# A change to a kernel

A Trainium2 kernel in Tile. Each change is traced through the code before it is run; then its result is given, and at the end why.

## The inputs

From the reference program:

~~~python
D_MODEL = 1024
BATCH = 1
SEQ = 512
DEPTH = 1
GRID_W = 64
CTX_LEN = 256
MIX_WIDTH = D_MODEL
POOL_WIDTH = MIX_WIDTH // 2
N_POOL_GROUPS = 4
POOL_GROUP_DIM = POOL_WIDTH // N_POOL_GROUPS
POOL_WINDOWS = (2, 4, 8, 16)
ATTN_WIDTH = MIX_WIDTH - POOL_WIDTH
N_HEADS = 8
HEAD_DIM = ATTN_WIDTH // N_HEADS
NA_KH = 8
NA_KW = 16
NA_QB = 16
NA_KB = 32
NA_NCB = GRID_W // NA_QB
D_FF = 4 * D_MODEL
N_MOD = 6
EPS = 1e-6
N_MEM = 256
MLA_HEADS = 4
QK_NOPE = 128
QK_ROPE = 64
QK_HEAD = QK_NOPE + QK_ROPE
V_HEAD = 128
Q_LORA = 384
KV_LORA = 256
ROPE_THETA = 10000.0
Q_BLOCK = 128
HG_HEADS = 4
HG_DK = 128
HG_DV = 128
HG_CHUNK = 64
MEM_HEADS = 4
MEM_HEAD_DIM = 128
MLA_WIDTH = MLA_HEADS * V_HEAD
HG_KWIDTH = HG_HEADS * HG_DK
HG_WIDTH = HG_HEADS * HG_DV
MEM_WIDTH = MEM_HEADS * MEM_HEAD_DIM
MIX_WIDTH_2 = MLA_WIDTH + HG_WIDTH + MEM_WIDTH
D_FF_2 = -(-8 * D_MODEL // (3 * 256)) * 256
IN_WIDTH = Q_LORA + KV_LORA + QK_ROPE + 2 * HG_KWIDTH + 2 * HG_WIDTH + MEM_WIDTH
def setup_inputs(seed=0):
    out = dict(first_inputs(seed))
    for name, value in second_inputs(seed + 1).items():
        if name != "x":
            out[name + "_2"] = value
    return out
def setup_inputs(seed=0):
    import zlib
    import numpy as np
    out = dict(_drawn_inputs(seed))
    spreads = {}
    factors = {'rpb': 8.0,
     'q_a_norm_2': 3.98,
     'mla_q_norm_2': 4.108,
     'mla_k_norm_2': 4.073,
     'hg_lb_logits_2': 8.0,
     'hg_out_norm_2': 4.307,
     'mem_q_norm_2': 3.57,
     'mla_out_norm_2': 3.622,
     'mem_out_norm_2': 3.83,
     'norm_ffn_2': 2.766}
    for name, (base, spread) in spreads.items():
        noise = np.random.default_rng([zlib.crc32(name.encode()), seed]).standard_normal(out[name].shape)
        drawn = base * np.exp(spread * noise) if base else spread * noise
        out[name] = __import__('jax').numpy.asarray(drawn.astype(out[name].dtype))
    for name, factor in factors.items():
        out[name] = (out[name] * factor).astype(out[name].dtype)
    return out
~~~

## The kernel

This version passes the check below. Parts that the changes do not touch are left out, as marked.

~~~python
import math
import numpy as np
import concourse.bass as bass
import concourse.tile as tile
from concourse import mybir
F = mybir.dt.float32
R = mybir.dt.float32r
I32 = mybir.dt.int32
U8 = mybir.dt.uint8
AF = mybir.ActivationFunctionType
ALU = mybir.AluOpType
AX = mybir.AxisListType
PSUM = bass.MemoryType.PSUM
EPS = 1e-6
T = 512
NEG = -1e30
TWO_PI = 2.0 * math.pi
GAINS = (
    ("b_mod", 48), ("g_pre_mix", 8), ("g_post_mix", 8), ("g_pre_mlp", 8), ("g_post_mlp", 8),
    ("pool_scale", 4), ("norm_mix_2", 8), ("norm_mem_2", 8), ("q_a_norm_2", 3),
    ("kv_a_norm_2", 2), ("mla_q_norm_2", 2), ("mla_k_norm_2", 2), ("hg_lb_logits_2", 8),
    ("hg_out_norm_2", 4), ("mem_q_norm_2", 1), ("mem_k_norm_2", 1), ("mla_out_norm_2", 4),
    ("mem_out_norm_2", 4), ("norm_ffn_2", 8), ("cc", 16),
)
GOFF = {}
_o = 0
for _n, _w in GAINS:
    GOFF[_n] = (_o, _w)
    _o += _w
NG = _o
POOL_WINDOWS = (2, 4, 8, 16)
HG_LEVELS = (1, 2, 4, 8, 16, 32, 64, 128, 256)
CONSTS = (
    ("ident", 128), ("ones", 3), ("swap", 128), ("causal", 128), ("invf", 1), ("sgn", 1),
    ("pool_edge", 64), ("eye32", 32),
)
COFF = {}
_o = 0
for _n, _w in CONSTS:
    COFF[_n] = (_o, _w)
    _o += _w
NC = _o
def split_const(value, bits, parts):
    out, rest = [], value
    for _ in range(parts - 1):
        e = math.floor(math.log2(abs(rest))) - (bits - 1)
        p = round(rest / 2.0**e) * 2.0**e
        out.append(p)
        rest -= p
    out.append(rest)
    return out
class Builder:
    def __init__(self, tc, a):
        self.tc, self.nc, self.a = tc, tc.nc, a
        self.uid = 0
    def name(self, s):
        self.uid += 1
        return f"{s}_{self.uid}"
    def sf(self, s="f"):
        n = self.name(s)
        return self.gen.tile([128, 512], F, tag="t", name=n)
    def sr(self, s="r"):
        n = self.name(s)
        return self.gen.tile([128, 512], R, tag="t", name=n)
    def small(self, w, s="s", dtype=F):
        n = self.name(s)
        if s in ("v", "i", "y", "t", "lm", "le", "ld", "lz", "e", "m", "nm", "mx", "ss", "rs"):
            return self.sm.tile([128, w], dtype, tag="tmp", name=n, bufs=16)
        return self.sm.tile([128, w], dtype, tag=s, name=n)
    def big(self, w, s="big"):
        n = self.name(s)
        return self.bigp.tile([128, 1664], F, tag="big", name=n)[:, :w]
    def bank(self, s="ps"):
        n = self.name(s)
        return self.psa.tile([128, 512], F, tag="a", name=n)
    def stat_bank(self, s="st"):
        n = self.name(s)
        return self.psb.tile([128, 512], F, tag="b", name=n)
    def g(self, n):
        o, w = GOFF[n]
        return self.gv[:, o:o + w]
    def c(self, n):
        o, w = COFF[n]
        return self.cv[:, o:o + w]
    def load_raw(self, src, n):
        nm = self.name("raw")
        raw = self.wraw.tile([128, 1024], F, tag="raw", name=nm)
        self.nc.sync.dma_start(raw[:, :n], src)
        return raw
    def weights(self, src, n):
        nc = self.nc
        raw = self.load_raw(src, n)
        nm = self.name("w")
        hi = self.wsp.tile([128, 1024], R, tag="whi", name=nm + "h")
        lo = self.wsp.tile([128, 1024], R, tag="wlo", name=nm + "l")
        nc.scalar.copy(hi[:, :n], raw[:, :n])
        nc.vector.tensor_tensor(out=lo[:, :n], in0=raw[:, :n], in1=hi[:, :n].bitcast(F), op=ALU.subtract)
        return hi, lo
    def mm3(self, out, wh, wl, xh, xl, first, last):
        t = self.nc.tensor
        t.matmul(out, wh, xh, start=first, stop=False)
        t.matmul(out, wh, xl, start=False, stop=False)
        t.matmul(out, wl, xh, start=False, stop=last)
    def split(self, src, hi, lo, scale=None):
        nc = self.nc
        if scale is None:
            nc.scalar.copy(hi, src)
            nc.vector.tensor_tensor(out=lo, in0=src, in1=hi.bitcast(F), op=ALU.subtract)
        else:
            nc.scalar.activation(hi, src, AF.Copy if not hasattr(scale, "tensor") else AF.Identity, scale=scale)
            nc.vector.scalar_tensor_tensor(out=lo, in0=src, scalar=scale, in1=hi.bitcast(F), op0=ALU.mult, op1=ALU.subtract)
    def stats_mm(self, col0, bank, sq, n_tok, first, last, sel=0, first_bank=True):
        for tt in range(n_tok // 128):
            self.nc.tensor.matmul(
                bank[:, col0 + tt:col0 + tt + 1], sq[:, tt * 128:(tt + 1) * 128],
                self.c("ones")[:, sel:sel + 1], start=first and first_bank and tt == 0, stop=last, skip_group_check=True)
    def rsqrt(self, ss, w, dim):
        nc = self.nc
        v = self.small(w, "v")
        nc.vector.tensor_scalar(v, ss, 1.0 / dim, EPS, ALU.mult, ALU.add)
        i1 = self.small(w, "i", I32)
        nc.vector.tensor_single_scalar(i1, v.bitcast(I32), 1, ALU.logical_shift_right)
        y = self.small(w, "y")
        nc.vector.tensor_scalar(y.bitcast(I32), i1, -1.0, float(0x5F3759DF), ALU.mult, ALU.add)
        for it in range(3):
            t1 = self.small(w, "t")
            nc.vector.scalar_tensor_tensor(out=t1, in0=y, scalar=-0.5, in1=y, op0=ALU.mult, op1=ALU.mult)
            t2 = self.small(w, "t")
            nc.vector.tensor_tensor(out=t2, in0=t1, in1=v, op=ALU.mult)
            y2 = self.small(w, "yo" if it == 2 else "y")
            nc.vector.scalar_tensor_tensor(out=y2, in0=t2, scalar=1.5, in1=y, op0=ALU.add, op1=ALU.mult)
            y = y2
        return y
    def bcast(self, y, col0, n_tok):
        b = self.stat_bank("R")
        for tt in range(n_tok // 128):
            self.nc.tensor.matmul(b[:, tt * 128:(tt + 1) * 128],
                                  y[:, col0 + tt:col0 + tt + 1].to_broadcast([128, 128]),
                                  self.c("ident"), start=True, stop=True)
        return b
    def norm_rows(self, xs, n_tok, dim):
        nc = self.nc
        st = self.stat_bank()
        for k, x in enumerate(xs):
            sq = self.sf("sq")
            nc.scalar.activation(sq[:, :n_tok], x, AF.Square)
            self.stats_mm(0, st, sq, n_tok, k == 0, k == len(xs) - 1)
        nt = n_tok // 128
        y = self.rsqrt(st[:, :nt], nt, dim)
        return self.bcast(y, 0, n_tok)
    def pair(self, n_tok):
        if n_tok == 256:
            z = self.sr("hl")
            return z[:, :256], z[:, 256:]
        return self.sr("h"), self.sr("l")
    def apply_norm(self, x, n_tok, gain, rb, shift=None):
        nc = self.nc
        u = self.sf("u")
        hi, lo = self.pair(n_tok)
        nc.vector.scalar_tensor_tensor(out=u[:, :n_tok], in0=x, scalar=gain, in1=rb[:, :n_tok], op0=ALU.mult, op1=ALU.mult)
        if shift is None:
            nc.scalar.copy(hi, u[:, :n_tok])
            nc.vector.tensor_tensor(out=lo, in0=u[:, :n_tok], in1=hi.bitcast(F), op=ALU.subtract)
        else:
            nc.scalar.activation(hi, u[:, :n_tok], AF.Identity, bias=shift)
            nc.vector.scalar_tensor_tensor(out=lo, in0=u[:, :n_tok], scalar=shift, in1=hi.bitcast(F),
                                           op0=ALU.add, op1=ALU.subtract)
        return hi, lo
    def dense_tile(self, out, chunks, xs, n_tok=512):
        n = len(xs)
        i = 0
        for hi, lo, kt in chunks:
            for j in range(kt):
                xh, xl = xs[i]
                s = slice(j * 128, (j + 1) * 128)
                self.mm3(out, hi[:, s], lo[:, s], xh[:, :n_tok], xl[:, :n_tok], i == 0, i == n - 1)
                i += 1
    def chunked(self, w, mt, kts):
        out, o = [], 0
        for kt in kts:
            hi, lo = self.weights(self.a[w][mt, :, o * 128:(o + kt) * 128], kt * 128)
            out.append((hi, lo, kt))
            o += kt
        return out
    def moving_k(self, wh, wl, j, outs, views, xs, first, last):
        t = self.nc.tensor
        xh, xl = xs
        s = slice(j * 512, (j + 1) * 512)
        for o, view in zip(outs, views):
            t.matmul(o, view(xh), wh[:, s], start=first, stop=False)
            t.matmul(o, view(xh), wl[:, s], start=False, stop=False)
            t.matmul(o, view(xl), wh[:, s], start=False, stop=last)
    def moving(self, w, outs, views, xs):
        n = len(xs)
        for k in range(n):
            if k % 2 == 0:
                wh, wl = self.weights(self.a[w][k // 2], 1024)
            self.moving_k(wh, wl, k % 2, outs, views, xs[k], k == 0, k == n - 1)
    def dbg(self, n, ap):
        if "dbg_" + n in self.a:
            self.nc.sync.dma_start(self.a["dbg_" + n], ap)
    def build(self):
        tc, nc, a = self.tc, self.nc, self.a
        with (
            tc.tile_pool(name="const", bufs=1) as self.cp,
            tc.tile_pool(name="small", bufs=2) as self.sm,
            tc.tile_pool(name="gen", bufs=57) as self.gen,
            tc.tile_pool(name="wraw", bufs=4) as self.wraw,
            tc.tile_pool(name="wsp", bufs=4) as self.wsp,
            tc.tile_pool(name="big", bufs=3) as self.bigp,
            tc.tile_pool(name="psa", bufs=6, space=PSUM) as self.psa,
            tc.tile_pool(name="psb", bufs=2, space=PSUM) as self.psb,
        ):
            self.prologue()
            self.block1()
            self.block2()
    def prologue(self):
        nc, a, cp = self.nc, self.a, self.cp
        self.gv = cp.tile([128, NG], F, name="gv")
        nc.sync.dma_start(self.gv, a["gains"])
        self.cv = cp.tile([128, NC], F, name="cv")
        nc.sync.dma_start(self.cv, a["consts"])
        self.x = [cp.tile([128, 512], F, name=f"x{k}") for k in range(8)]
        pw = self.load_raw(a["pool_w"], 512)
        ph, pl = self.sr("pwh"), self.sr("pwl")
        self.split(pw[:, :512], ph, pl)
        self.pw = [(ph[:, g * 128:(g + 1) * 128], pl[:, g * 128:(g + 1) * 128]) for g in range(4)]
        self.masks = cp.tile([128, 5 * 128], U8, name="masks")
        mf = self.sf("maskf")
        nc.sync.dma_start(mf[:, :160], a["masks"])
        nc.vector.tensor_copy(self.masks.rearrange("p (m j w) -> p m j w", m=5, j=4),
                              mf[:, :160].rearrange("p (m o w) -> p m o w", m=5, o=1).to_broadcast([128, 5, 4, 32]))
    def block1(self):
        nc, a, cp = self.nc, self.a, self.cp
        t = nc.tensor
        silu = self.silu = cp.tile([128, 16], F, name="silu_c")
        nc.scalar.activation(silu, self.g("cc"), AF.Silu)
        xp = []
        for k in range(8):
            xk = self.sf("xp")
            nc.sync.dma_start(xk, a["xP"][:, k * 512:(k + 1) * 512])
            xp.append(xk)
        ctx = []
        for k in range(4):
            cx = self.sf("ctx")
            nc.sync.dma_start(cx, a["ctxT"][:, k * 512:(k + 1) * 512])
            ctx += [cx[:, :256], cx[:, 256:]]
        rx = self.norm_rows(xp, 512, 1024)
        self.rope_tables()
        rxs = self.sf("rxs")
        nc.vector.tensor_copy(rxs, rx)
        rc = self.norm_rows(ctx, 256, 1024)
        rcs = self.sf("rcs")
        nc.vector.tensor_copy(rcs[:, :256], rc[:, :256])
        bsc1 = self.small(8, "bsc")
        nc.vector.tensor_scalar(bsc1, self.g("b_mod")[:, 8:16], 1.0, None, ALU.add)
        co = cp.tile([128, 32], F, name="mod1")
        mbank = self.stat_bank("mod")
        hx, hc = [], []
        va = [self.bank("v") for _ in range(4)]
        vcb = [self.bank("vc") for _ in range(2)]
        views = [lambda z, i=i: z[:, i * 128:(i + 1) * 128] for i in range(4)]
        for k in range(8):
            for j in range(2):
                raw = self.load_raw(a["w_mod_a"][2 * k + j], 1024)
                for kk in range(8):
                    col = 4 * k + 2 * j
                    t.matmul(mbank[:, col:col + 2], raw[:, kk * 128:(kk + 1) * 128], silu[:, 2 * kk:2 * kk + 2],
                             start=k == 0 and j == 0 and kk == 0, stop=kk == 7, skip_group_check=True)
            if k % 2 == 0:
                wh, wl = self.weights(a["w_in_v"][k // 2], 1024)
            nc.vector.tensor_scalar(co[:, 4 * k:4 * k + 2], mbank[:, 4 * k:4 * k + 2], bsc1[:, k:k + 1],
                                    self.g("g_pre_mix")[:, k:k + 1], ALU.add, ALU.mult)
            nc.vector.tensor_scalar(co[:, 4 * k + 2:4 * k + 4], mbank[:, 4 * k + 2:4 * k + 4],
                                    self.g("b_mod")[:, k:k + 1], None, ALU.add)
            hx.append(self.apply_norm(xp[k], 512, co[:, 4 * k:4 * k + 1], rxs, co[:, 4 * k + 2:4 * k + 3]))
            hc.append(self.apply_norm(ctx[k], 256, co[:, 4 * k + 1:4 * k + 2], rcs, co[:, 4 * k + 3:4 * k + 4]))
            self.moving_k(wh, wl, k % 2, va, views, hx[k], k == 0, k == 7)
            self.moving_k(wh, wl, k % 2, vcb, views[:2], hc[k], k == 0, k == 7)
        vt = []
        for i in range(4):
            v = self.sf("v")
            nc.scalar.copy(v, va[i])
            vt.append(v)
        vs = []
        for i in range(3):
            v = self.sf("vs")
            nc.sync.dma_start(v[0:64, :], vt[i][64:128, :])
            nc.sync.dma_start(v[64:128, :], vt[i + 1][0:64, :])
            vs.append(v)
        vwin = [(vt[0], vt[1]), (vs[0], vs[1]), (vs[1], vs[2]), (vt[2], vt[3])]
        self.dbg("v", vs[0])
        for k in range(8):
            nc.sync.dma_start(self.x[k], a["xT"][:, k * 512:(k + 1) * 512])
        vc = []
        for i in range(2):
            v = self.sf("vc")
            nc.scalar.copy(v, vcb[i])
            vc.append(v)
        def evac_split(ps, n_tok, scale):
            hi, lo = self.pair(n_tok)
            self.split(ps[:, :n_tok], hi, lo, scale)
            return hi, lo
        osb = []
        for n in range(4):
            osb.append(self.sf("o"))
        def heads(j, qt, kt, kc):
            for h in (2 * j, 2 * j + 1):
                rows = slice(64 * (h % 2), 64 * (h % 2) + 64)
                hb = self.big(1024)
                nc.sync.dma_start(hb, a["rpb_b"][h])
                ob = self.stat_bank("ob")
                rsum = self.small(4, "rsum")
                ssum = self.small(4, "ssum")
                for n in range(4):
                    k0 = (0, 64, 192, 256)[n]
                    s = self.bank("s")
                    qs = slice(n * 128, n * 128 + 128)
                    for o, kk, ks in ((s[:, :256], kt, slice(k0, k0 + 256)), (s[:, 256:], kc, slice(0, 256))):
                        t.matmul(o, qt[0][rows, qs], kk[0][rows, ks], start=True, stop=False)
                        t.matmul(o, qt[0][rows, qs], kk[1][rows, ks], start=False, stop=False)
                        t.matmul(o, qt[1][rows, qs], kk[0][rows, ks], start=False, stop=True)
                    m0, m1 = self.small(1, "m"), self.small(1, "m")
                    nc.vector.reduce_max(m0, s[:, 256:], axis=AX.X)
                    nc.vector.tensor_tensor_reduce(out=s[:, :256], in0=s[:, :256], in1=hb[:, n * 256:n * 256 + 256],
                                                   scale=1.0, scalar=m0, op0=ALU.add, op1=ALU.max, accum_out=m1)
                    nm = self.small(1, "nm")
                    nc.vector.tensor_scalar(nm, m1, -1.0, None, ALU.mult)
                    p = self.sf("p")
                    nc.scalar.activation(p, s, AF.Exp, bias=nm, accum_out=ssum[:, n:n + 1])
                    pt = self.bank("pt")
                    for i in range(4):
                        t.transpose(pt[:, i * 128:(i + 1) * 128], p[:, i * 128:(i + 1) * 128], self.c("ident"))
                    pts = self.sf("pts")
                    if n % 2 == 0:
                        nc.scalar.copy(pts, pt)
                    else:
                        nc.vector.tensor_copy(pts, pt)
                    vs = (vwin[n][0], vwin[n][1], vc[0], vc[1])
                    for i in range(4):
                        t.matmul(ob[:, n * 64:n * 64 + 64], pts[:, i * 128:(i + 1) * 128], vs[i][:, h * 64:h * 64 + 64],
                                 start=i == 0, stop=i == 3)
                nc.vector.reciprocal(rsum, ssum)
                for n in range(4):
                    nc.vector.tensor_scalar(osb[n][:, h * 64:h * 64 + 64], ob[:, n * 64:n * 64 + 64], rsum[:, n:n + 1], None, ALU.mult)
        mix = [None] * 8
        for j in range(4):
            qb, kb, kcb = self.bank("q"), self.bank("k"), self.bank("kc")
            ch = self.chunked("w_in_qk", 2 * j + 1, (8,))
            self.dense_tile(kb, ch, hx)
            self.dense_tile(kcb[:, :256], ch, hc, 256)
            self.dense_tile(qb, self.chunked("w_in_qk", 2 * j, (8,)), hx)
            qt = evac_split(qb, 512, 0.125)
            kt = evac_split(kb, 512, None)
            kc = evac_split(kcb, 256, None)
            heads(j, qt, kt, kc)
            ub = self.bank("u")
            self.dense_tile(ub, self.chunked("w_in_u", j, (8,)), hx)
            mix[j] = self.pool(j, ub)
        for j in range(4):
            ob = self.bank("oT")
            for n in range(4):
                t.transpose(ob[:, n * 128:(n + 1) * 128], osb[n][:, j * 128:(j + 1) * 128], self.c("ident"))
            hi, lo = self.sr("mh"), self.sr("ml")
            def tv(z):
                return z.rearrange("p (r g c) -> p g r c", r=8, g=8)
# ... lines 367 to 372 left out
        mc = cp.tile([128, 32], F, name="mod2")
# ... lines 374 to 423 left out
    def residual(self, ys, st, gg):
        nc = self.nc
        rb = self.bcast(self.rsqrt(st[:, :4], 4, 1024), 0, 512)
        for m in range(8):
            u = self.sf("u")
            nc.vector.scalar_tensor_tensor(out=u, in0=ys[m], scalar=gg[:, m:m + 1], in1=rb, op0=ALU.mult, op1=ALU.mult)
            nc.vector.tensor_tensor(out=self.x[m], in0=self.x[m], in1=u, op=ALU.add)
    def mod_cols(self, w):
# ... lines 432 to 444 left out
        return b
    def pool(self, g, ub):
        nc = self.nc
        w = POOL_WINDOWS[g]
# ... lines 449 to 469 left out
        wh, wl = self.pw[g]
        b = self.bank("pool")
        self.mm3(b, wh, wl, dh, dl, True, True)
        hi, l2 = self.sr("mh"), self.sr("ml")
        self.split(b, hi, l2, self.g("pool_scale")[:, g:g + 1])
        return hi, l2
    def rope_tables(self):
        nc, a, cp = self.nc, self.a, self.cp
        self.cos = cp.tile([128, 512], F, name="cos")
        self.sin = cp.tile([128, 512], F, name="sin")
        pi = self.gen.tile([128, 512], I32, tag="t", name="pos_i")
# ... lines 481 to 507 left out
    def lower_bound(self):
        nc = self.nc
        lg = self.g("hg_lb_logits_2")
        m, e, z = self.small(4, "lm"), self.small(8, "le"), self.small(4, "lz")
        nc.vector.tensor_tensor(out=m, in0=lg[:, 0:4], in1=lg[:, 4:8], op=ALU.max)
        d = self.small(8, "ld")
        for i in range(2):
            nc.vector.tensor_tensor(out=d[:, 4 * i:4 * i + 4], in0=lg[:, 4 * i:4 * i + 4], in1=m, op=ALU.subtract)
        nc.scalar.activation(e, d, AF.Exp)
        nc.vector.tensor_tensor(out=z, in0=e[:, 0:4], in1=e[:, 4:8], op=ALU.add)
        nc.vector.reciprocal(z, z)
        self.lb = self.cp.tile([128, 8], F, name="lb")
        nc.vector.tensor_tensor(out=self.lb[:, 0:4], in0=e[:, 0:4], in1=z, op=ALU.mult)
        nc.vector.tensor_scalar(self.lb[:, 4:8], self.lb[:, 0:4], -1.0, 1.0, ALU.mult, ALU.add)
    def copy_sq(self, ps, n_tok=512):
        f, sq = self.sf("f"), self.sf("sq")
        self.nc.scalar.copy(f[:, :n_tok], ps)
        self.nc.scalar.activation(sq[:, :n_tok], ps, AF.Square)
        return f, sq
    def mem_kv(self):
        nc, a = self.nc, self.a
        mem = []
        for k in range(4):
            z = self.sf("mem")
            nc.sync.dma_start(z, a["memT"][:, k * 512:(k + 1) * 512])
            mem += [z[:, :256], z[:, 256:]]
        rb = self.norm_rows(mem, 256, 1024)
        gn = self.g("norm_mem_2")
        hm = [self.apply_norm(mem[k], 256, gn[:, k:k + 1], rb) for k in range(8)]
        st = self.stat_bank()
        kf = []
        for h in range(4):
            b = self.bank("mk")
            self.dense_tile(b[:, :256], self.chunked("w_mem_k", h, (8,)), hm, 256)
            f, sq = self.copy_sq(b[:, :256], 256)
            self.stats_mm(2 * h, st, sq, 256, True, True, first_bank=h == 0)
            kf.append(f)
        vb = [self.bank("mv") for _ in range(2)]
        self.moving("w_mem_v", vb, [lambda z: z[:, :128], lambda z: z[:, 128:256]], hm)
        self.mv = []
        for i in range(2):
            v = self.sf("mv")
            nc.scalar.copy(v, vb[i])
            self.mv.append(v)
        y = self.rsqrt(st[:, :8], 8, 128)
        self.mk = []
        for h in range(4):
            rb = self.bcast(y, 2 * h, 256)
            self.mk.append(self.apply_norm(kf[h][:, :256], 256, self.g("mem_k_norm_2"), rb))
    def softmax_av(self, s, w, scl, ob, oslice, vts, vcols, first, nm=None):
        nc, t = self.nc, self.nc.tensor
        if nm is None:
            mx, nm = self.small(1, "mx"), self.small(1, "nm")
            nc.vector.reduce_max(mx, s, axis=AX.X, negate=True)
            nc.vector.tensor_tensor(out=nm, in0=mx, in1=scl, op=ALU.mult)
        ss, rs = self.small(1, "ss"), self.small(1, "rs")
        p = self.sf("p")
        nc.scalar.activation(p[:, :w], s, AF.Exp, bias=nm, scale=scl, accum_out=ss)
        nc.vector.reciprocal(rs, ss)
        nc.vector.tensor_scalar(p[:, :w], p[:, :w], rs, None, ALU.mult)
        pt = self.bank("pt")
        n = w // 128
        for i in range(n):
            t.transpose(pt[:, i * 128:(i + 1) * 128], p[:, i * 128:(i + 1) * 128], self.c("ident"))
        pts = self.sf("pts")
        nc.scalar.copy(pts[:, :w], pt[:, :w])
        for i in range(n):
            t.matmul(ob[:, oslice], vts[i][:, vcols], pts[:, i * 128:(i + 1) * 128], start=i == 0, stop=i == n - 1)
    def group_norm(self, ys, st, gain):
        rb = self.bcast(self.rsqrt(st[:, :4], 4, 512), 0, 512)
        return [self.apply_norm(y, 512, gain[:, i:i + 1], rb) for i, y in enumerate(ys)]
    def block2(self):
        nc, a = self.nc, self.a
        t = nc.tensor
        self.lower_bound()
        self.mem_kv()
        rb = self.norm_rows(self.x, 512, 1024)
        gn = self.g("norm_mix_2")
        h = [self.apply_norm(self.x[k], 512, gn[:, k:k + 1], rb) for k in range(8)]
        def proj(m):
            b = self.bank("pj")
            self.dense_tile(b, self.chunked("w_in_2", m, (8,)), h)
            return b
        hf, hk, hq, hg, hv = [], [], [], [], []
        for i in range(4):
            b = proj(6 + i)
            sg, f, k = self.sf("sg"), self.sf("hf"), self.sf("hk")
            nc.scalar.activation(sg, b, AF.Sigmoid)
            nc.vector.tensor_scalar(f, sg, self.lb[:, 4 + i:5 + i], self.lb[:, i:i + 1], ALU.mult, ALU.add)
            nc.vector.tensor_scalar(k, f, -1.0, 1.0, ALU.mult, ALU.add)
            hf.append(f)
            hk.append(k)
        for i in range(4):
            b = proj(10 + i)
            sg, q = self.sf("sg"), self.sf("hq")
            nc.scalar.activation(sg, b, AF.Sigmoid)
            nc.vector.scalar_tensor_tensor(out=q, in0=b, scalar=128.0 ** -0.5, in1=sg, op0=ALU.mult, op1=ALU.mult)
            hq.append(q)
        for i in range(4):
            b = proj(14 + i)
            sg, q = self.sf("sg"), self.sf("hg")
            nc.scalar.activation(sg, b, AF.Sigmoid)
            nc.vector.tensor_tensor(out=q, in0=b, in1=sg, op=ALU.mult)
            hg.append(q)
        vb = [self.bank("hv") for _ in range(4)]
        views = [lambda z, i=i: z[:, i * 128:(i + 1) * 128] for i in range(4)]
        self.moving("w_hi", vb, views, h)
        for i in range(4):
            v = self.sf("hv")
            nc.scalar.copy(v, vb[i])
            hv.append(v)
        def lora(m0, n, gain):
            fs, st = [], self.stat_bank()
            for i in range(n):
                b = proj(m0 + i)
                f, sq = self.copy_sq(b)
                self.stats_mm(0, st, sq, 512, i == 0, i == n - 1)
                fs.append(f)
            rb = self.bcast(self.rsqrt(st[:, :4], 4, n * 128), 0, 512)
            return [self.apply_norm(f, 512, gain[:, i:i + 1], rb) for i, f in enumerate(fs)]
        cq = lora(0, 3, self.g("q_a_norm_2"))
        ckv = lora(3, 2, self.g("kv_a_norm_2"))
        b = proj(5)
        krf, krsq = self.copy_sq(b)
        kr = self.rope(krf, self.g("mla_k_norm_2")[:, 1:2])
        mq, mst = [], self.stat_bank()
        for i in range(4):
            b = proj(18 + i)
            sq = self.sf("sq")
            nc.scalar.activation(sq, b, AF.Square)
            self.stats_mm(4 * i, mst, sq, 512, True, True, first_bank=i == 0)
            hi, lo = self.pair(512)
            self.split(b, hi, lo, self.g("mem_q_norm_2"))
            mq.append((hi, lo))
        my = self.rsqrt(mst[:, :16], 16, 128)
        mscl = self.small(16, "mscl")
        nc.vector.tensor_scalar(mscl, my, 128.0 ** -0.5, None, ALU.mult)
        mix = [None] * 12
        for i in range(4):
            mix[4 + i] = self.hgrn(i, hf[i], hk[i], hq[i], hg[i], hv)
        mix[0:4] = self.mla(cq, ckv, kr, krsq)
        ys, st = [], self.stat_bank()
        for i in range(4):
            ob = self.bank("mo")
            hs = slice(i * 128, i * 128 + 128)
            for q in range(4):
                s = self.bank("ms")
                qs = slice(q * 128, q * 128 + 128)
                self.mm3(s[:, :256], mq[i][0][:, qs], mq[i][1][:, qs], self.mk[i][0], self.mk[i][1], True, True)
                self.softmax_av(s[:, :256], 256, mscl[:, 4 * i + q:4 * i + q + 1], ob, qs, self.mv, hs, q == 0)
            f, sq = self.copy_sq(ob)
            self.stats_mm(0, st, sq, 512, i == 0, i == 3)
            ys.append(f)
        mix[8:12] = self.group_norm(ys, st, self.g("mem_out_norm_2"))
        for i in (0, 4, 8):
            self.dbg(f"mix2_{i}", mix[i][0].bitcast(F))
        for m in range(8):
            b = self.bank("wo")
            self.dense_tile(b, self.chunked("w_out_2", m, (8, 4)), mix)
            nc.vector.tensor_tensor(out=self.x[m], in0=self.x[m], in1=b, op=ALU.add)
        self.dbg("x3", self.x[0])
        rb = self.norm_rows(self.x, 512, 1024)
        gn = self.g("norm_ffn_2")
        h = [self.apply_norm(self.x[k], 512, gn[:, k:k + 1], rb) for k in range(8)]
        act = []
        for m in range(22):
            bg, bu = self.bank("g"), self.bank("u")
            self.dense_tile(bg, self.chunked("w_gate", m, (8,)), h)
            self.dense_tile(bu, self.chunked("w_up", m, (8,)), h)
            sg, p = self.sf("sg"), self.sf("gu")
            nc.scalar.activation(sg, bg, AF.Silu)
            nc.vector.tensor_tensor(out=p, in0=bu, in1=sg, op=ALU.mult)
            hi, lo = self.pair(512)
            self.split(p, hi, lo)
            act.append((hi, lo))
        for m in range(8):
            b = self.bank("dn")
            self.dense_tile(b, self.chunked("w_down", m, (8, 8, 6)), act)
            o = self.sf("out")
            nc.vector.tensor_tensor(out=o, in0=self.x[m], in1=b, op=ALU.add)
            nc.sync.dma_start(a["outT"][m * 128:(m + 1) * 128, :], o)
    def rope(self, src, gain):
        nc = self.nc
        z = self.sf("rz")
        nc.vector.tensor_scalar(z, src, gain, None, ALU.mult)
        b = self.bank("sw")
        nc.tensor.matmul(b, self.c("swap"), z, start=True, stop=True)
        u, v, w = self.sf("ru"), self.sf("rv"), self.sf("rw")
        nc.vector.tensor_tensor(out=u, in0=z, in1=self.cos, op=ALU.mult)
        nc.vector.tensor_tensor(out=v, in0=b, in1=self.sin, op=ALU.mult)
        nc.vector.tensor_tensor(out=w, in0=u, in1=v, op=ALU.add)
        return w
    def mla(self, cq, ckv, kr, krsq):
        nc, a = self.nc, self.a
        t = nc.tensor
        qn, qr, qsq, rsq = [], [], [], []
        gq, gk = self.g("mla_q_norm_2"), self.g("mla_k_norm_2")
        for m in range(6):
            if m % 2 == 0:
                wh, wl = self.weights(a["w_uq"][m // 2], 768)
            o = (m % 2) * 384
            b = self.bank("uq")
            self.dense_tile(b, [(wh[:, o:o + 384], wl[:, o:o + 384], 3)], cq)
            sq = self.sf("sq")
            nc.scalar.activation(sq, b, AF.Square)
            if m < 4:
                hi, lo = self.pair(512)
                self.split(b, hi, lo, gq[:, 0:1])
                qn.append((hi, lo))
                qsq.append(sq)
            else:
                w = self.rope(b, gq[:, 1:2])
                hi, lo = self.pair(512)
                self.split(w, hi, lo)
                qr.append((hi, lo))
                rsq.append(sq)
        st = self.stat_bank()
        for h in range(4):
            self.stats_mm(4 * h, st, qsq[h], 512, True, False, first_bank=h == 0)
            self.stats_mm(4 * h, st, rsq[h // 2], 512, False, True, sel=1 + h % 2)
        qy = self.rsqrt(st[:, :16], 16, 192)
        scl = self.small(16, "scl")
        nc.vector.tensor_scalar(scl, qy, 192.0 ** -0.5, None, ALU.mult)
        wh, wl = self.weights(a["w_uk"][0], 1024)
        st = self.stat_bank()
        kf = []
        for h in range(4):
            o = h * 256
            b = self.bank("uk")
            self.dense_tile(b, [(wh[:, o:o + 256], wl[:, o:o + 256], 2)], ckv)
            f, sq = self.copy_sq(b)
            self.stats_mm(4 * h, st, sq, 512, True, False, first_bank=h == 0)
            self.stats_mm(4 * h, st, krsq, 512, False, True, sel=1)
            kf.append(f)
        ky = self.rsqrt(st[:, :16], 16, 192)
        vb = [self.bank("uv") for _ in range(4)]
        self.moving("w_uv", vb, [lambda z, i=i: z[:, i * 128:(i + 1) * 128] for i in range(4)], ckv)
        vv = []
        for i in range(4):
            v = self.sf("mv")
            nc.scalar.copy(v, vb[i])
            vv.append(v)
        kn, krn = [], []
        for h in range(4):
            rb = self.bcast(ky, 4 * h, 512)
            kn.append(self.apply_norm(kf[h], 512, gk[:, 0:1], rb))
            if h % 2 == 0:
                w = self.sf("krn")
            rows = slice(64 * (h % 2), 64 * (h % 2) + 64)
            nc.vector.tensor_tensor(out=w[rows, :], in0=kr[rows, :], in1=rb[rows, :], op=ALU.mult)
            if h % 2 == 1:
                hi, lo = self.pair(512)
                self.split(w, hi, lo)
                krn.append((hi, lo))
        ys, st = [], self.stat_bank()
        for h in range(4):
            ob = self.bank("mo")
            rows = slice(64 * (h % 2), 64 * (h % 2) + 64)
            for q in range(4):
                s = self.bank("ss")
                qs = slice(q * 128, q * 128 + 128)
                w = max(256, q * 128 + 128)
                ww = q * 128 + 128
                first = True
                for qq, kk, rw in ((qn[h], kn[h], slice(0, 128)), (qr[h // 2], krn[h // 2], rows)):
                    t.matmul(s[:, :w], qq[0][rw, qs], kk[0][rw, :w], start=first, stop=False)
                    t.matmul(s[:, :w], qq[0][rw, qs], kk[1][rw, :w], start=False, stop=False)
                    t.matmul(s[:, :w], qq[1][rw, qs], kk[0][rw, :w], start=False, stop=not first)
                    first = False
                nc.vector.tensor_tensor(out=s[:, qs], in0=s[:, qs], in1=self.c("causal"), op=ALU.add)
                self.softmax_av(s[:, :ww], ww, scl[:, 4 * h + q:4 * h + q + 1], ob, qs, vv, slice(h * 128, h * 128 + 128), q == 0)
            f, sq = self.copy_sq(ob)
            self.stats_mm(0, st, sq, 512, h == 0, h == 3)
            ys.append(f)
        return self.group_norm(ys, st, self.g("mla_out_norm_2"))
    def hgrn(self, h, f, k, q, g, v):
        nc = self.nc
        t = nc.tensor
        P, S = self.sf("P"), self.sf("S")
        nc.scalar.activation(P, f, AF.Ln)
        nc.gpsimd.memset(S, 0.0)
        A = self.big(1664, "A")
        A4 = A.rearrange("p (j w) -> p j w", w=128)
        acc = self.sf("acc")[:, :128]
        def diag(j):
            return A[:, 512 * j:512 * j + 128]
        nc.gpsimd.memset(A4[:, 0:13:4, :], 0.0)
        def gram(zk, zq):
            b = self.bank("G")
            for tt in range(4):
                for i in range(4):
                    c = slice(tt * 128 + 32 * i, tt * 128 + 32 * i + 32)
                    t.matmul(b[32 * i:32 * i + 32, tt * 32:tt * 32 + 32], zk[:, c], zq[:, c], start=True, stop=True,
                             tile_position=(0, 32 * i))
            return b
        b = gram(k, q)
        eye = self.c("eye32")
        nc.vector.tensor_tensor(out=acc.rearrange("p (j w) -> p j w", w=32), in0=b[:, :128].rearrange("p (j w) -> p j w", w=32),
                                in1=eye.rearrange("p (o w) -> p o w", o=1).to_broadcast([128, 4, 32]), op=ALU.mult)
        for li, lv in enumerate(HG_LEVELS):
            def bl(z):
                return z.rearrange("p (b two l) -> p b two l", two=2, l=lv)
            Z = self.sf("Z")
            Zb, kb, qb = bl(Z), bl(k), bl(q)
            if lv == 1:
                nc.gpsimd.tensor_scalar(Zb[:, :, 0], kb[:, :, 0], 1.0, None, ALU.mult)
                nc.gpsimd.tensor_tensor(out=Zb[:, :, 1], in0=qb[:, :, 1], in1=bl(f)[:, :, 1], op=ALU.mult)
            else:
                E = self.sf("E")
                Eb = bl(E)
                nc.scalar.activation(Eb[:, :, 0], bl(S)[:, :, 0], AF.Exp)
                nc.scalar.activation(Eb[:, :, 1], bl(P)[:, :, 1], AF.Exp)
                nc.gpsimd.tensor_tensor(out=Zb[:, :, 0], in0=kb[:, :, 0], in1=Eb[:, :, 0], op=ALU.mult)
                nc.gpsimd.tensor_tensor(out=Zb[:, :, 1], in0=qb[:, :, 1], in1=Eb[:, :, 1], op=ALU.mult)
            if lv <= 16:
                b = gram(Z, Z)
                nc.vector.copy_predicated(acc, self.masks[:, li * 128:(li + 1) * 128], b[:, :128])
            elif lv == 32:
                b = self.bank("G")
                for tt in range(4):
                    for i in (0, 64):
                        c = tt * 128 + i
                        t.matmul(b[i:i + 32, tt * 32:tt * 32 + 32], Z[:, c:c + 32], Z[:, c + 32:c + 64], start=True, stop=True,
                                 tile_position=(0, i))
                for i in (0, 64):
                    nc.vector.tensor_copy(A4[i:i + 32, 0:13:4, i + 32:i + 64], b[i:i + 32, :128].rearrange("p (j w) -> p j w", w=32))
            elif lv == 64:
                b = self.bank("G")
                for tt in range(4):
                    c = tt * 128
                    t.matmul(b[0:64, tt * 64:tt * 64 + 64], Z[:, c:c + 64], Z[:, c + 64:c + 128], start=True, stop=True,
                             tile_position=(0, 0))
                nc.vector.tensor_copy(A4[0:64, 0:13:4, 64:128], b[0:64, :256].rearrange("p (j w) -> p j w", w=64))
            elif lv == 128:
                b = self.bank("G")
                for j in (0, 2):
                    t.matmul(b[:, j * 64:j * 64 + 128], Z[:, j * 128:j * 128 + 128], Z[:, j * 128 + 128:j * 128 + 256], start=True, stop=True)
                for j in (0, 2):
# ... lines 846 to 876 left out
def tile_a(w, kts=None):
    k, m = w.shape
    z = w.reshape(k // 128, 128, m // 128, 128)
    return np.ascontiguousarray(z.transpose(2, 1, 0, 3)).reshape(m // 128, 128, k)
def tile_b(w):
    k, m = w.shape
    z = w.reshape(k // 256, 2, 128, m)
    return np.ascontiguousarray(z.transpose(0, 2, 1, 3)).reshape(k // 256, 128, 2 * m)
def feat(x):
    n, d = x.shape
    z = x.T.reshape(d // 128, 128, n)
    return np.ascontiguousarray(z.transpose(1, 0, 2)).reshape(128, -1)
def cols(v):
    return v.reshape(-1, 128).T
def consts():
    c = {}
    c["ident"] = np.eye(128)
    c["ones"] = np.stack([np.ones(128), np.arange(128) < 64, np.arange(128) >= 64], axis=1)
    sw = np.zeros((128, 128))
    for i in range(128):
        sw[i // 64 * 64 + (i % 64 + 32) % 64, i] = 1.0
    c["swap"] = sw
    c["causal"] = np.where(np.arange(128)[None, :] <= np.arange(128)[:, None], 0.0, NEG)
    half = np.arange(32, dtype=np.float32)
    inv = np.power(np.float32(10000.0), -half / np.float32(32)).astype(np.float32)
    c["invf"] = np.tile(inv, 4)[:, None]
# ... lines 903 to 911 left out
    c["eye32"] = np.tile(np.eye(32), (4, 1))
    out = np.concatenate([np.asarray(c[n], np.float64) for n, _ in CONSTS], axis=1)
    return np.ascontiguousarray(out.astype(np.float32))
def hg_masks():
    s = np.arange(128)[:, None] % 32
    t = np.arange(32)[None, :]
    out = []
    for lv in (1, 2, 4, 8, 16):
        m = (s // (2 * lv) == t // (2 * lv)) & (s % (2 * lv) < lv) & (t % (2 * lv) >= lv)
        out.append(m)
    return np.ascontiguousarray(np.concatenate(out, axis=1).astype(np.float32))
# ... lines 923 to 991 left out
def kernel(**inputs):
    import concourse.bacc as bacc
    from concourse.bass_utils import run_bass_kernel_spmd
    nc = bacc.Bacc("TRN2", target_bir_lowering=False, num_devices=1)
    arrays = host(inputs)
    a = {n: nc.dram_tensor(n, z.shape, mybir.dt.from_np(z.dtype), kind="ExternalInput").ap() for n, z in arrays.items()}
    a["outT"] = nc.dram_tensor("outT", (1024, 512), F, kind="ExternalOutput").ap()
    with tile.TileContext(nc) as tc:
        Builder(tc, a).build()
    r = run_bass_kernel_spmd(nc, [arrays], core_ids=[0])
    return np.ascontiguousarray(r.results[0]["outT"].T).reshape(1, 512, 1024)
~~~

## The check

Each version is built for the chip and then run in the instruction-level simulator with its race detector on. The run must end, and the outputs must be finite and agree with the reference within bounds. A version can fail by a data race, a semaphore race, a deadlock, NaN or inf, wrong values, a read of memory that it has not written, or a refusal by the build. The simulator fills memory that was never written with NaN and refuses most reads of bytes that still belong to an earlier tile. Tile gives a tile its slot at its first write; tiles of one tag take their slots in the order in which the code first writes them, while other ready work may be reordered; a deadlock over slots is found when the kernel is built.

## Change 1, to the kernel above

~~~diff
--- before.py
+++ after.py
@@ -72,6 +72,8 @@
         return self.bigp.tile([128, 1664], F, tag="big", name=n)[:, :w]
     def bank(self, s="ps"):
         n = self.name(s)
+        if s in ("s", "pt", "ms", "ss", "G", "ho", "pool", "oT", "sw"):
+            return self.psc.tile([128, 512], F, tag="c", name=n)
         return self.psa.tile([128, 512], F, tag="a", name=n)
     def stat_bank(self, s="st"):
         n = self.name(s)
@@ -208,7 +210,8 @@
             tc.tile_pool(name="wraw", bufs=4) as self.wraw,
             tc.tile_pool(name="wsp", bufs=4) as self.wsp,
             tc.tile_pool(name="big", bufs=3) as self.bigp,
-            tc.tile_pool(name="psa", bufs=6, space=PSUM) as self.psa,
+            tc.tile_pool(name="psa", bufs=2, space=PSUM) as self.psa,
+            tc.tile_pool(name="psc", bufs=4, space=PSUM) as self.psc,
             tc.tile_pool(name="psb", bufs=2, space=PSUM) as self.psb,
         ):
             self.prologue()
@@ -257,8 +260,8 @@
         co = cp.tile([128, 32], F, name="mod1")
         mbank = self.stat_bank("mod")
         hx, hc = [], []
-        va = [self.bank("v") for _ in range(4)]
-        vcb = [self.bank("vc") for _ in range(2)]
+        va = [self.bank("s") for _ in range(4)]
+        vcb = [self.bank("v") for _ in range(2)]
         views = [lambda z, i=i: z[:, i * 128:(i + 1) * 128] for i in range(4)]
         for k in range(8):
             for j in range(2):
@@ -609,7 +612,7 @@
             nc.scalar.activation(sg, b, AF.Sigmoid)
             nc.vector.tensor_tensor(out=q, in0=b, in1=sg, op=ALU.mult)
             hg.append(q)
-        vb = [self.bank("hv") for _ in range(4)]
+        vb = [self.bank("s") for _ in range(4)]
         views = [lambda z, i=i: z[:, i * 128:(i + 1) * 128] for i in range(4)]
         self.moving("w_hi", vb, views, h)
         for i in range(4):
@@ -740,7 +743,7 @@
             self.stats_mm(4 * h, st, krsq, 512, False, True, sel=1)
             kf.append(f)
         ky = self.rsqrt(st[:, :16], 16, 192)
-        vb = [self.bank("uv") for _ in range(4)]
+        vb = [self.bank("s") for _ in range(4)]
         self.moving("w_uv", vb, [lambda z, i=i: z[:, i * 128:(i + 1) * 128] for i in range(4)], ckv)
         vv = []
         for i in range(4):
~~~

### Trace

1. The diff, hunk by hunk.
   - `bank()`: the names "s", "pt", "ms", "ss", "G", "ho", "pool", "oT" and "sw" now take tag "c" from a new pool `self.psc`. All other names keep tag "a" in `psa`.
   - `build()`: `psa` goes from 6 bufs to 2, `psc` is added with 4, and `psb` stays at 2.
   - `block1`: `va` becomes four "s" banks (tag "c"), and `vcb` becomes two "v" banks (tag "a").
   - `block2`: `vb` for `w_hi` becomes four "s" banks (tag "c").
   - `mla`: `vb` for `w_uv` becomes four "s" banks (tag "c").

2. Space. Each tile is `[128, 512]` F, which is 512 × 4 = 2048 bytes, one bank. The pools come to 2 + 4 + 2 = 8 banks, and the Trainium skill's page on PSUM gives 8 banks of 2 KiB per partition. It fits exactly. `self.psc` is bound in the same `with` before `self.prologue()`, so the name exists before its first use.

3. First use: the `va` and `vcb` loop in `block1`. Are more than four "c" or two "a" tiles live?
   - At k = 0, `moving_k(wh, wl, 0, va, views, ...)` first writes the four "c" tiles, and the second call writes the two "a" tiles.
   - At k = 3 and k = 7 the same six are accumulated into. Inside the loop `mbank` comes from `stat_bank`, and `apply_norm` takes only "t" tiles. No other `bank()` is called.
   - Afterwards `nc.scalar.copy(v, va[i])` frees the four and `nc.scalar.copy(v, vcb[i])` frees the two.
   - Peaks are 4 of 4 and 2 of 2, closed by the copies. Both sets of "t" copies come in the order va, then vcb. Neither set waits for a later "c" or "a" tile.

4. The next "a" tiles: `qb, kb, kcb = self.bank("q"), self.bank("k"), self.bank("kc")`. None of these names is in the new list, so all three carry tag "a", which has two slots. The `tile()` calls take no slot; first writes do. For j = 0 the first writes in code order are:
   - `self.dense_tile(kb, ch, hx)`: kb takes a slot once a `vcb` tile is released. Call it slot 0.
   - `self.dense_tile(kcb[:, :256], ch, hc, 256)`: kcb takes slot 1.
   - `self.dense_tile(qb, self.chunked("w_in_qk", 2 * j, (8,)), hx)`: qb needs a third slot, and there is none. It must wait until kb or kcb is released.

5. Who releases kb and kcb? Their only readers are `kt = evac_split(kb, 512, None)` and `kc = evac_split(kcb, 256, None)`. Both stand after `qt = evac_split(qb, 512, 0.125)` in the code. Could the scheduler simply pull the kb evacuation ahead, since kb's matmuls are finished? It may reorder ready work, so the destinations have to be looked at.

6. Destinations of the evacuations. `evac_split` calls `self.pair(n_tok)`.
   - For 512 it returns `self.sr("h"), self.sr("l")`. For 256 it returns the halves of one `self.sr("hl")`.
   - `sr` is `self.gen.tile([128, 512], R, tag="t", name=n)`, so all of these are tag "t".
   - `split` first-writes `hi` and then `lo`: for q by `nc.scalar.activation(hi, src, ...)` and `nc.vector.scalar_tensor_tensor(out=lo, ...)`, for k by `nc.scalar.copy(hi, src)` and `nc.vector.tensor_tensor(out=lo, ...)`.
   - Code order of first writes in tag "t" is therefore q.hi, q.lo, k.hi, k.lo, kc.hl.

   Tiles of one tag are first written in code order, so k.hi cannot be written before q.hi and q.lo. The 57 slots of `gen` do not help, because the limit here is order, not count.

7. Following the chain for j = 0:
   - q.hi reads qb, so it needs qb's matmuls.
   - qb's first matmul needs an "a" slot, held by kb and kcb.
   - kb is freed only after k.hi and k.lo have read it. kcb is freed only after kc.hl has been written in both halves.
   - k.hi, k.lo and kc.hl all stand behind q.hi in tag "t".
   - So q.hi waits on qb, qb on kb or kcb, and those on q.hi.

   The cycle is closed. It does not depend on timing or on the engine chosen, since every link is a data dependence, a slot or the fixed first-write order.

8. Is a third slot reachable some other way? The two slots of "a" are all there are, with `bufs=2`. The "c" slots belong to another pool and tag, and the names "q", "k", "kc" never reach it. The earlier version had six slots: kb, kcb and qb could sit together, and the same line order was harmless. `osb` tiles, which are named before, are first written in `heads`, after the evacuations, so they take no part in the cycle.

9. The remaining places, briefly.
   - `heads`: "s" and "pt" are in tag "c"; each n uses one of each, and the readers follow before the next pair. Four slots are enough.
   - `w_hi`: the four "s" banks are written together and copied out by `nc.scalar.copy(v, vb[i])`. The projections before them use tag "a" one at a time.
   - `w_uv`: four "s" banks likewise, with the "uk" banks in "a" already read by `copy_sq`.
   - `mem_kv`: `vb` is two "mv" banks in "a", at exactly 2 of 2, copied out next.
   - The feed-forward loop: "g" and "u" are two "a" banks, and the evacuation reads bg and then both through `p`. The next "g" waits for bg's reader, which is ahead of it. It fits.
   - `rope` and "uq": b in "a" and "sw" in "c", one each.
   - `hgrn` and `pool` are partly left out and are not judged.

10. Bank sharing. Each new tile still owns a full 2 KiB bank, so no two live tiles share one, and the Trainium skill's rule that `first_mm` clears bits over a whole bank and the written quadrants is not brought into play by the change. No operand changes memory kind, and every renamed bank is still filled by TensorE before ACT or DVE reads it.

11. Weighing. Space, operand legality and the three regrouped value accumulations close. One fault remains, certain on every schedule: at j = 0 three tag "a" tiles must be live in two slots, while the evacuations that would free one are held behind the blocked tile's evacuation by tag "t" order. It is met while slots are being assigned, before any value is computed. The forecast is that the build reports a slot deadlock.

Verdict before the run: it deadlocks (chance of passing: 4 in 100).

### Result

The version deadlocked.

~~~text
DeadlockException: Deadlock detected!
Tile q_171_799 (needed by I-862, InstMatmult from kernel.py::103) is waiting for a slot of tag 'a' of pool 'psa' (bufs=2); all of that tag's slots are held by k_172_800, kc_173_801.
Tile w_337h_1510 (needed by I-1512, InstTensorCopy from kernel.py::98) is waiting for a slot of tag 'whi' of pool 'wsp' (bufs=4); all of that tag's slots are held by w_177h_858, w_249h_1128, w_263h_1186, w_265h_1240.
Tile raw_441_1954 (needed by I-1955, InstDMACopy from kernel.py::90) is waiting for a slot of tag 'raw' of pool 'wraw' (bufs=4); all of that tag's slots are held by raw_336_1508, raw_351_1568, raw_353_1622, raw_425_1892.
If the tiles on a line above must be live at the same time, raise bufs= for their tag or give some of them another tag.
  line 1002, in kernel: with tile.TileContext(nc) as tc:
~~~

## Trying a fix

Steps 4 to 7 already found this. `q_171_799`, blocked at I-862 on tag 'a' of `psa` (bufs=2), is `qb` at j = 0; holders `k_172_800` and `kc_173_801` are `kb` and `kcb`. Both must be evacuated before `qb` is written.

~~~diff
--- before.py
+++ after.py
@@ -353,8 +353,8 @@
             self.dense_tile(kb, ch, hx)
             self.dense_tile(kcb[:, :256], ch, hc, 256)
+            kt = evac_split(kb, 512, None)
+            kc = evac_split(kcb, 256, None)
             self.dense_tile(qb, self.chunked("w_in_qk", 2 * j, (8,)), hx)
             qt = evac_split(qb, 512, 0.125)
-            kt = evac_split(kb, 512, None)
-            kc = evac_split(kcb, 256, None)
             heads(j, qt, kt, kc)
             ub = self.bank("u")
~~~

The first writes in tag "t" become those of `kt`, `kc`, then `qt`, so neither evacuation waits on `qb`, which takes the slot `kb` leaves. Peak in "a" is 2 of 2, and the bank total stays 8. The same values are computed and no tile is added. The waits on 'whi' and 'raw' should go with their source. The main risk is a bank count in the left-out parts of `block1`, `pool` and `hgrn`. Chance of passing: 85 in 100.

The patched version deadlocked.

~~~text
DeadlockException: Deadlock detected!
Tile A_1537_7771 (needed by I-7773, InstMemset from kernel.py::797) is waiting for a slot of tag 'big' of pool 'big' (bufs=3); all of that tag's slots are held by A_1381_6979, A_1433_7243, A_1485_7507.
Tile l_1353_6864 (needed by I-6866, InstTensorScalarPtr from kernel.py::113) is waiting for a slot of tag 't' of pool 'gen' (bufs=57); all of that tag's slots are held by h_1160_5847, h_1163_5853, h_1166_5859, h_1169_5865, h_1172_5871, h_1175_5877, h_1178_5883, h_1181_5889, h_1293_6602, h_1296_6608, h_1299_6614, h_1326_6728, h_1329_6734, h_1346_6822, h_1352_6863, hf_1187_5926, hf_1193_5963, hf_1199_6000, hf_1205_6037, hg_1231_6214, hg_1236_6249, hg_1241_6284, hg_1246_6319, hk_1188_5927, hk_1194_5964, hk_1200_6001, hk_1206_6038, hl_1127_5740, hl_1130_5748, hl_1133_5756, hl_1136_5764, hq_1211_60 [cut]
[cut]
~~~

### A second try, on top of the first

The first fault is gone; one it hid now shows. `l_1353_6864`, of memory query i = 1 in `block2`, wants a 58th tag 't' slot. The list is cut; by the code 54 tiles are live before that loop, 16 of them `h`; i = 0 adds 2 and `h_1352_6863` makes 57. `h` is freed only after `proj(21)`. Cutting `psa` from 6 to 2 broke that: i = 1 holds one bank, i = 2 the other, i = 3 gets none. `A_1537_7771` waits behind this. The feed-forward loop repeats the slip: 16 `h` plus 40 `act` tiles and `sg` fill 57 at m = 20, where `gu` holds `bu` while `bg` of m = 21 takes the second bank. The last projections need banks before earlier evacuations. Tag "c" is idle at both places and has four.

~~~diff
--- before.py
+++ after.py
@@ -588,6 +588,6 @@
         gn = self.g("norm_mix_2")
         h = [self.apply_norm(self.x[k], 512, gn[:, k:k + 1], rb) for k in range(8)]
-        def proj(m):
-            b = self.bank("pj")
+        def proj(m, s="pj"):
+            b = self.bank(s)
             self.dense_tile(b, self.chunked("w_in_2", m, (8,)), h)
             return b
@@ -636,5 +636,5 @@
         mq, mst = [], self.stat_bank()
         for i in range(4):
-            b = proj(18 + i)
+            b = proj(18 + i, "s")
             sq = self.sf("sq")
             nc.scalar.activation(sq, b, AF.Square)
@@ -675,5 +675,5 @@
         act = []
         for m in range(22):
-            bg, bu = self.bank("g"), self.bank("u")
+            bg, bu = self.bank("g"), self.bank("s")
             self.dense_tile(bg, self.chunked("w_gate", m, (8,)), h)
             self.dense_tile(bu, self.chunked("w_up", m, (8,)), h)
~~~

Four query banks fit the four "c" slots, so `proj(21)` ends and 16 slots of "t" come free for `l_1353`. At m = 20 and 21 both `bu` tiles sit in "c" and `bg` of m = 21 in "a", so `h` is freed there too. The total stays 8 banks, and values are unchanged. In `mla` the "t" count recounts below 57. The left-out end of `hgrn` could still hide a bank or slot cycle, which is the main doubt. Chance of passing: 86 in 100.

The patched version passed the check.

The pass confirms that evacuating `kb` and `kcb` first and moving the query and `bu` banks to tag "c" clears the check; the patched version was not run on a chip. The patch cures the faults and keeps the split pools, but `qb` now waits for a slot. The feed-forward hunk was never tested alone. The first try's "Both must be evacuated before `qb` is written" is too strong: one freed slot is enough.

## Why change 1 failed

Two rules decide the case. Tiles of one tag are first written in code order, so an evacuation can be held by an earlier one whose source has no bank yet. Six bufs in `psa` protected the q, k and kc lines, since all three banks could be live together.

The second rule spans two pools. A slot of tag "t" held by `h` comes free only when the last matmul that reads it has run, and that matmul needs a PSUM slot. Where an earlier evacuation lacks a "t" slot, the later projections must find banks without it. At i = 1 of the memory queries this takes three banks at once, for i = 1, 2 and 3. Six covered that, two did not. The printed part of the second message shows the wait on tag "t" and none on `psa`; the bank half of this cycle is read from the code, and the passing patch agrees with it.

By the same count the feed-forward loop at m = 20 needs three banks, for `bu` of m = 20 and both banks of m = 21. No run showed that cycle by itself; it follows from the code.

On a chip. The build stops while the instructions are being ordered, so no program exists and nothing reaches a chip.

The trace in hindsight. Steps 4 to 7 decided the first deadlock, and they hold. Moving the k and kc evacuations ahead of `qb` removed it, which bears out the tag "t" order that the first message did not name.

Step 11's "One fault remains" is false: a second deadlock showed in `block2` once the first was gone. Step 9 did not list the memory-query loop, where it lay.

Step 9 passed the feed-forward loop with "It fits", after counting banks alone. With `h` and `act` counted in tag "t", two "a" banks are too few at m = 20. Its "both through `p`" is also loose, since `p` reads bu and the SBUF tile sg, not bg.

The space counts hold: 2 + 4 + 2 = 8 banks, and 512 × 4 = 2048 bytes. Step 9 left `hgrn` and `pool` unjudged because some of their lines are left out; the patched version builds and runs through both.

To carry over. When a change splits a PSUM pool and cuts its bufs, count for each tag the tiles first written before any is evacuated, and compare the order of those writes with the order in which their evacuations first write a shared tag. Then count that shared tag too: where it is nearly full, the projections that free its slots need banks of their own before the earlier evacuations are done.
